# A change to a kernel

A Trainium2 kernel in raw Bass for eight cores. Each change is traced through the code before it is run; then its result is given, and at the end why.

## The inputs

From the reference program:

~~~python
D_MODEL = 1024
BATCH = 2
SEQ = 8192
DEPTH = 2
DEC_BATCH = 16
DEC_SEQ = 2048
PAST_LEN = 128
POOL_WIDTH = D_MODEL
N_POOL_GROUPS = 4
POOL_GROUP = POOL_WIDTH // N_POOL_GROUPS
POOL_WINDOWS = (2, 4, 8, 16)
CONV_WIDTH = D_MODEL
CONV_K = 3
IN_COLS = POOL_WIDTH + 3 * CONV_WIDTH + 2 * D_MODEL
FFN_HIDDEN = ((8 * D_MODEL // 3 + 255) // 256) * 256
EPS = 1e-6
kernel_name = "hybrid_pool_shortconv_encoder"
def setup_inputs(seed: int = 0) -> dict:
    key = jax.random.key(seed)
    ks = jax.random.split(key, 16)
    f32 = jnp.float32
    x_prompt = jax.random.normal(ks[0], (BATCH, SEQ, D_MODEL), f32)
    x_sample = jax.random.normal(ks[1], (DEC_BATCH, DEC_SEQ, D_MODEL), f32)
    w_in = jax.random.normal(ks[2], (DEPTH, D_MODEL, IN_COLS), f32) * D_MODEL ** -0.5
    pool_w = jax.random.normal(ks[3], (DEPTH, N_POOL_GROUPS, POOL_GROUP, POOL_GROUP), f32) * POOL_GROUP ** -0.5
    pool_scale = 1.0 + 0.1 * jax.random.normal(ks[4], (DEPTH, POOL_WIDTH), f32)
    conv_w = jax.random.normal(ks[5], (DEPTH, CONV_K, CONV_WIDTH), f32) * CONV_K ** -0.5
    w_out = jax.random.normal(ks[6], (DEPTH, D_MODEL, D_MODEL), f32) * D_MODEL ** -0.5
    w_ffn_gate = jax.random.normal(ks[7], (DEPTH, D_MODEL, FFN_HIDDEN), f32) * D_MODEL ** -0.5
    w_ffn_up = jax.random.normal(ks[8], (DEPTH, D_MODEL, FFN_HIDDEN), f32) * D_MODEL ** -0.5
    w_ffn_down = jax.random.normal(ks[9], (DEPTH, FFN_HIDDEN, D_MODEL), f32) * FFN_HIDDEN ** -0.5
    g_pre_mix = 1.0 + 0.05 * jax.random.normal(ks[10], (DEPTH, D_MODEL), f32)
    g_post_mix = 1.0 + 0.05 * jax.random.normal(ks[11], (DEPTH, D_MODEL), f32)
    g_pre_ffn = 1.0 + 0.05 * jax.random.normal(ks[12], (DEPTH, D_MODEL), f32)
    g_post_ffn = 1.0 + 0.05 * jax.random.normal(ks[13], (DEPTH, D_MODEL), f32)
    return {"x_prompt": x_prompt, "x_sample": x_sample, "w_in": w_in, "pool_w": pool_w,
            "pool_scale": pool_scale, "conv_w": conv_w, "w_out": w_out, "w_ffn_gate": w_ffn_gate,
            "w_ffn_up": w_ffn_up, "w_ffn_down": w_ffn_down, "g_pre_mix": g_pre_mix,
            "g_post_mix": g_post_mix, "g_pre_ffn": g_pre_ffn, "g_post_ffn": g_post_ffn}
~~~

## The kernel

This version passes the check below. Parts that the changes do not touch are left out, as marked.

~~~python
import contextlib
import numpy as np
import concourse.bass as bass
import concourse.mybir as mybir
from concourse.bass_utils import run_bass_kernel_spmd
F32 = mybir.dt.float32
BF16 = mybir.dt.bfloat16
AF = mybir.ActivationFunctionType
ALU = mybir.AluOpType
NCORES = 8
D = 1024
KC = 8
FF = 2816
JC = 22
DEPTH = 2
PAD = 8
HALO = 16
SEG = 2048
UW = SEG + 2 * HALO
BLK = 516
BLK_HALF = BLK // 2
JH = JC // 2
JW = JH * 128
WX = BLK + 2 * PAD
WIN = (2, 4, 8, 16)
EPS = 1e-6
CB_MASK = 128
CB_CORR = 130
NCONST = CB_CORR + 2 * 4 * 16
RING = 17152
NW = 20
NCV = 8
NSG = 5
NSQ = 3
PS = 5
SEQ = ((0, 1), (0, 5), (0, 2), (0, 6), (0, 4), (1, 1), (0, 7), (1, 6), (1, 5), (0, 3), (1, 2), (1, 7), (1, 4), (2, 1),
       (2, 6), (2, 5), (1, 3), (2, 2), (2, 7), (2, 4), (3, 1), (3, 6), (3, 5), (2, 3), (3, 7), (3, 2), (3, 4), (3, 3))
ON = {2: 1, 7: 6, 3: 5}
QUARTER = {1: 1, 2: 2, 4: 3}
NSUM = 4
AMID = 6
SUM_AT = {5: 0, 6: 1, 7: 2, 3: 3}
QCUT = ((0, 512), (512, 1024), (1024, JW))
QPER = (1, 2, 3, 3, 3) + 6 * (2,)
HGRP = {1: 0, 2: 1, 3: 2, 5: 3, 6: 4, 7: 5, 4: 6}
NSLOT = 7 * JH + 1
UNIT = {"vc": 2048, "gb": 3072, "cs": 1024, "od": 1024, "gu": 2048, "dd": JW, "dc": JW, "pt": 2048, "pw": 512}
FULL = {"vc": KC, "gb": KC, "od": KC, "gu": JC, "dc": 2 * KC}
AC_OF = {"wo": 0, "pp": 0, "x2": 1, "dn": 2}
RS_OF = {"wo": 0, "dn": 0, "pp": 1, "nd": 1, "x2": 1}
def _phases():
    out = []
    for l in range(DEPTH):
        for u in range(3):
            if u == 2 and l == 0:
                ws, a = [516] * 4, -PAD
            else:
                ws, a = [512] * 4, 0
            for i, w in enumerate(ws):
                out.append((l, u, i == 0, i == len(ws) - 1, a, w))
                a += w
    return out
PH = _phases()
NPH = len(PH)
def halves(w):
    return 1 if w <= 512 else 2
class Order:
    def __init__(self, plan):
        self.steps = []
        self.num = {}
        self.count = {}
        self.plan = plan
        self.asked = []
        self.units = []
        self.unit_of = {}
        self.freed = {}
        self.next_unit = 0
        self.head = 0
        self.room = RING
        self.live = []
        self.spans = []
        self.copied = {}
        self.sem_total = {}
        self.bank_next = 0
        self.tenant = [None] * 8
        self.bank = {}
        self.before = {}
        self.sg_next = 0
        self.sg = {}
        self.sg_before = {}
        self.sg_user = [None] * NSG
        self.sq_next = 0
        self.sq = {}
        self.sq_before = {}
        self.sq_user = [None] * NSQ
        self.ac_user = [None] * 3
        self.ac_before = {}
        self.rs_user = [None] * 2
        self.rs_before = {}
        self.waiting = []
        self.credit = None
        self.todo = ([(k, i) for k in ("vc", "gb", "od", "gu") for i in range(FULL[k])]
                     + [("dc", c) for c in range(4)])
        self.chunks = [(l, c, i) for l in range(DEPTH) for c in range(4) for i in range(3)]
        self.chunk_of = {}
        self.n_chunk = 0
        self.chunks_before = {}
        self.converting = False
        self.body()
    def put(self, kind, *key):
        self.steps.append((kind, *key))
    def counted(self, kind, *key):
        self.count[kind] = self.count.get(kind, 0) + 1
        self.num[(kind, *key)] = self.count[kind]
        self.steps.append((kind, *key))
    def load(self, kind, l, i, use, off=0, nel=None, keep=True):
        nel = nel or UNIT[kind]
        u = len(self.asked)
        self.asked.append((kind, l, i, off, nel, keep))
        self.unit_of[use] = u
        if self.plan is not None:
            self.pump()
            if u >= self.next_unit:
                raise RuntimeError(f"ring too small at unit {u}")
        return u
    def release(self, u, kind, *key):
        self.freed[u] = (kind, *key)
        if self.plan is not None:
            self.pump()
    def pump(self):
        while self.next_unit < len(self.plan) and self.issue():
            pass
# ... lines 133 to 173 left out
    def take(self, kind, *key, n=1):
        b = self.bank_next
        if b + n > 8:
            b = 0
        self.bank_next = (b + n) % 8
        me = (kind, *key)
        self.bank[me] = b
        self.before[me] = [self.tenant[b + h] for h in range(n)]
        for h in range(n):
            self.tenant[b + h] = me
    def group(self, kind, *key, n=1, mm=8, main=True):
        self.take(kind, *key, n=n)
        for h in range(n):
            if main:
                self.tick(mm, n)
            if h == n - 1:
                self.counted(kind, *key, h)
                self.num[(kind, *key)] = self.num[(kind, *key, h)]
            else:
                self.put(kind, *key, h)
    def defer(self, nmm, steps, tag):
        self.waiting.append([nmm, list(steps), tag])
    def run_step(self):
        it = self.waiting[0]
        f = it[1].pop(0)
        if f is not None:
            f()
        if not it[1]:
            self.waiting.pop(0)
    def drain(self, tag):
        while any(it[2] == tag for it in self.waiting):
            self.run_step()
    def tick(self, nmm, parts=1):
        if self.credit is None:
            q = max(1, nmm // 8)
            while self.waiting and self.waiting[0][0] <= 0 and q > 0:
                self.run_step()
                q -= 1
            for it in self.waiting:
                it[0] -= nmm
            return
        self.credit += nmm / (8 * parts)
        while self.waiting and self.waiting[0][0] <= 0 and self.credit >= 1:
            self.run_step()
            self.credit -= 1
        self.credit = min(self.credit, 1)
        for it in self.waiting:
            it[0] -= nmm / parts
    def take_sg(self, *user):
        self.sg[user] = self.sg_next
        self.sg_before[user] = self.sg_user[self.sg_next]
        self.sg_user[self.sg_next] = user
        self.sg_next = (self.sg_next + 1) % NSG
    def take_sq(self, *user):
        self.sq[user] = self.sq_next
        self.sq_before[user] = self.sq_user[self.sq_next]
        self.sq_user[self.sq_next] = user
        self.sq_next = (self.sq_next + 1) % NSQ
    def take_rs(self, *user):
        self.rs_before[user] = self.rs_user[RS_OF[user[0]]]
        self.rs_user[RS_OF[user[0]]] = user
    def square(self, name, p, k):
        if k > 0:
            self.take_sq(name, p, k)
        else:
            self.ac_before[name, p] = self.ac_user[AC_OF[name]]
            self.ac_user[AC_OF[name]] = (name, p)
        self.counted("sq_" + name, p, k)
    def norm(self, name, p, w):
        self.group("nm", name, p, n=halves(w), main=False)
        self.take_rs(name, p)
        self.counted("rstd", name, p)
    def prep_direct(self, p):
        self.take("nd", p, n=2)
        for k in range(KC):
            self.take_sq("nd", p, k)
            self.counted("sq_nd", p, k)
            self.counted("nd", p, k)
        self.num["nd", p] = self.num["nd", p, KC - 1]
        self.take_rs("nd", p)
        self.counted("rstd", "nd", p)
        for k in range(KC):
            self.counted("hm", p, k)
    def prep_squares(self, p):
        return [lambda: self.put("edge", p)] + [(lambda k=k: self.square("pp", p, k)) for k in range(KC)]
    def prep_steps(self, p):
        w = PH[p][5] + 2 * PAD
        return ([None] * 3 + [lambda: self.norm("pp", p, w)] + [None] * 2
                + [(lambda k=k: self.counted("hm", p, k)) for k in range(KC)])
    def precompute(self, l, g):
        ut = self.load("pt", l, g, ("pt", l, g))
        up = self.load("pw", l, g, ("pw", l, g))
        for kp in range(4):
            self.group("pt", l, g, kp, main=False)
            self.counted("pt_copy", l, g, kp)
        self.release(ut, "pt", l, g, 3)
        self.release(up, "pt", l, g, 3)
        n = self.sem_total.get(("wc", g % 2), 0) + 16
        self.sem_total["wc", g % 2] = n
        self.copied["cs", l, g] = ("wc", g % 2, n)
        self.put("wc", l, g)
    def convert(self, *after):
        if self.todo and self.converting:
            k, i = self.todo.pop(0)
            q = self.count.get("convert", 0)
            n = 16 * (q // NCV + 1)
            self.counted("convert", k, i, after)
            if k == "dc":
                for m in QUARTER.values():
                    self.copied["dc", 1, 4 * i + m] = ("cv", q % NCV, n)
            else:
                self.copied[k, 1, i] = ("cv", q % NCV, n)
    def weight_sums(self, p, i):
        per = QPER[p] if p < len(QPER) else 0
        for n in range(per):
            if i == 9 * n + 1:
                self.chunk_of[p, n] = self.n_chunk
                self.put("q_load", self.n_chunk, p)
                self.n_chunk += 1
            if i == 9 * n + 9:
                self.counted("q_sum", self.chunk_of[p, n])
            if i == 9 * n + 11:
                q = self.chunk_of[p, n]
                self.put("q_store", q)
                l, c, part = self.chunks[q]
                if part == 2:
                    for m in SUM_AT.values():
                        self.copied["dd", l, NSUM * c + m] = ("wq", 0, 16 * (q + 1))
    def front(self, p, c, un, fresh=True, pre=None):
        l = PH[p][0]
        self.chunks_before[p, c] = self.n_chunk
        self.group("v", p, c, n=2)
        self.counted("cv_copy", p, c)
        self.group("c", p, c, n=2)
        self.counted("cv_mul", p, c)
        if fresh:
            self.release(un, "c", p, c)
        if pre is not None:
            self.precompute(0, pre)
        if p < 2:
            self.group("u", p, c, n=2)
        else:
            un = self.load("cs", l, c // 2, ("cs", p, c), (c % 2) * 1024)
            self.group("u", p, c, n=2)
        self.counted("up_copy", p, c)
        if p > 1:
            self.release(un, "u", p, c)
        self.counted("conv", p, c)
        self.counted("window", p, c)
    def gates(self, p, c, un, fresh=True, hook=None):
        n = halves(PH[p][5])
        if hook:
            for kind in ("ga", "gb", "b"):
                self.group(kind, p, c, n=n)
            hook()
        else:
            self.group("ga", p, c, n=n)
        self.take_sg("ga", p, c)
        self.counted("sig", "ga", p, c)
        self.counted("gate_y", p, c)
        if not hook:
            self.group("gb", p, c, n=n)
        self.take_sg("gb", p, c)
        self.counted("sig", "gb", p, c)
        if not hook:
            self.group("b", p, c, n=n)
        if fresh:
            self.release(un, "b", p, c)
        self.counted("mix", p, c)
        if c % 2 == 0:
            self.convert("mix", p, c)
    def mixer(self, p):
        l = PH[p][0]
        for c in range(KC + 1):
            if c < KC:
                self.front(p, c, self.load("vc", l, c, ("vc", p, c)))
            if c > 0:
                self.gates(p, c - 1, self.load("gb", l, c - 1, ("gb", p, c - 1)))
    def chain_mix(self, p):
        def first():
            self.norm("wo", p, PH[p][5])
        def step(k):
            if k < KC:
                self.counted("om_mul", p, k)
                self.counted("x_add", p, k)
            if k >= 2:
                if p == 0:
                    self.counted("sq_x0", p, k - 2)
                else:
                    self.square("x2", p, k - 2)
        def second():
            self.norm("x2", p, PH[p][5])
        def store():
            if p < NPH - 1:
                self.put("x_store", p)
        def done():
            if p + 2 < NPH:
                self.put("x_load", p + 2)
        adds = [(lambda k=k: step(k)) for k in range(KC + 2)]
        norm = ([second, None, None] + [(lambda k=k: self.counted("hf", p, k)) for k in range(KC)] + [None] * 4 + [done])
        if p < 2:
            return [first, None, None] + adds + [store, None, None], norm
        return [first, None, None] + [f for a in adds for f in (a, None)] + [store], norm
    def chain_ffn(self, p):
        def first():
            self.norm("dn", p, PH[p][5])
        def step(k):
            self.counted("of_mul", p, k)
            if p == NPH - 1:
                self.counted("x_last", p, k)
            elif k % 2 == 1:
                self.put("y_add", p, k // 2)
        return [first, None, None] + [(lambda k=k: step(k)) for k in range(KC)]
    def w_out(self, p):
        l, w = PH[p][0], PH[p][5]
        for c in range(KC):
            un = self.load("od", l, c, ("od", p, c))
            self.group("wo", p, c, n=halves(w))
            self.release(un, "wo", p, c)
            self.counted("om_copy", p, c)
            self.square("wo", p, c)
        adds, norm = self.chain_mix(p)
        if p < 2:
            self.defer(40 if p else 8, adds + norm, ("m", p))
        else:
            self.defer(40, adds, ("m", p))
            return norm
    def gate_up(self, p, amid=False):
        l, w = PH[p][0], PH[p][5]
        norm = []
        self.drain(("m", p))
        for i, j in enumerate(j for q in range(JH) for j in (q, q + JH)):
            un = self.load("gu", l, j, ("gu", p, j), keep=p > 3 or j % 3 == p - 1)
            self.group("g", p, j, n=halves(w))
            self.group("up", p, j, n=halves(w))
            self.release(un, "up", p, j)
            self.take_sg("g", p, j)
            self.counted("sig", "g", p, j)
            if i in (3, 10, 17):
                self.convert("up", p, j)
            self.counted("glu", p, j)
            if p >= PS:
                self.counted("hs1" if j < JH else "hs2", p, j % JH)
            self.weight_sums(p, i)
            if amid and i == AMID:
                self.drain(("s", p + 2))
                norm = self.w_out(p + 1)
        if amid:
            self.defer(0, norm, ("m", p + 1))
    def down(self, p):
        l, w = PH[p][0], PH[p][5]
        self.drain(("f", p - 1))
        if p < PS:
            for c in range(KC):
                us = []
                for h in range(2):
                    i = 4 * (c % 4) + ((1, 2), (0, 3))[c // 4][h]
                    us.append(self.load("dc", 0, i, ("dc", p, c, h), keep=p > 3 or i % 3 == p - 1))
                self.group("dc", p, c, n=halves(w), mm=JC)
                for un in us:
                    self.release(un, "dc", p, c)
                self.counted("of_copy", p, c)
                self.square("dn", p, c)
                self.weight_sums(p, JC + c)
        else:
            squares = []
            for i, (c, m) in enumerate(SEQ):
                if m in QUARTER:
                    un = self.load("dc", l, 4 * c + QUARTER[m], ("dn", p, c, m))
                else:
                    un = self.load("dd", l, NSUM * c + SUM_AT[m], ("dn", p, c, m))
                if m == 1:
                    self.take_sg("t", p, c)
                    self.take_sg("v", p, c)
                if m not in ON:
                    self.take("dn", p, c, m)
                self.tick(JH, 2)
                self.counted("dn", p, c, m)
                self.release(un, "dn", p, c, m)
                if m in (1, 2):
                    self.counted("part_a", p, c, m)
                elif m in (6, 3):
                    self.counted("part_v", p, c, m)
                elif m == 7:
                    for q in (7, 5, 4) if ("dn", p, c, 4) in self.num else (7, 5):
                        self.counted("part_v", p, c, q)
                elif m == 4 and ("dn", p, c, 7) in self.num:
                    self.counted("part_v", p, c, 4)
                if ("part_v", p, c, 4) in self.num and (2 * c, i) not in squares and all(x[0] != 2 * c for x in squares):
                    squares.append((2 * c, i))
                if m == 3:
                    squares.append((2 * c + 1, i))
                for q, at in squares:
                    if at == i - 2:
                        self.square("dn", p, q)
                if i % 3 == 0 and i < 22:
                    self.weight_sums(p, JC + i // 3)
            for q, at in squares:
                if at > len(SEQ) - 3:
                    self.square("dn", p, q)
        self.defer(40, self.chain_ffn(p), ("f", p))
    def first_two(self):
        self.put("x_load", 0)
        self.put("x_load", 1)
        unit = {}
        both = (7, 6, 5, 4)
        seq = [(b, c) for c in both for b in range(2)] + [(0, 3), (0, 2), (0, 1), (0, 0)]
        tail = [(1, 3), (1, 2), (1, 1), (1, 0)]
        def front(b, c):
            if ("vc", c) not in unit:
                unit["vc", c] = self.load("vc", 0, c, ("vc", b, c))
            self.unit_of["vc", b, c] = unit["vc", c]
            done = b == 1 or c not in both
            self.front(b, c, unit["vc", c], done, c // 2 if b == 0 and c % 2 == 1 else None)
            if done:
                del unit["vc", c]
        def gates(b, c, hook=None):
            if ("gb", c) not in unit:
                unit["gb", c] = self.load("gb", 0, c, ("gb", b, c))
            self.unit_of["gb", b, c] = unit["gb", c]
            done = b == 1 or c not in both
            self.gates(b, c, unit["gb", c], done, hook)
            if done:
                del unit["gb", c]
        unit["vc", 7] = self.load("vc", 0, 7, ("vc", 0, 7))
        self.prep_direct(0)
        self.put("scales")
        for v, (b, c) in enumerate(seq):
            if v == 1:
                gates(0, 7, lambda: self.prep_direct(1))
# ... lines 504 to 537 left out
    def __init__(self, engine):
        self.e = engine
        self.had = {}
    def wait_ge(self, sem, value):
        if self.had.get(sem.name, 0) < value:
            self.had[sem.name] = value
            self.e.wait_ge(sem, value)
def window_levels(o0, o1, g):
    lev = WIN[g].bit_length() - 1
    far = [1 << max(0, i - 1) for i in range(lev)]
    lo, hi = [o0] * lev, [o1] * lev
    for i in range(lev - 2, -1, -1):
        lo[i] = lo[i + 1] - far[i + 1]
        hi[i] = hi[i + 1] + far[i + 1]
    return [(lo[i], hi[i], 1 if i == 0 else far[i], 0 if i == 0 else far[i]) for i in range(lev)]
def window_edges(p):
    return [side for side in (0, 1) if PH[p][2 + side]]
def build_nc():
    nc = bass.Bass("TRN2", target_bir_lowering=False)
    xin = nc.dram_tensor("xin", [NPH // 2, 128, KC * WX], F32, kind="ExternalInput").ap()
    cst = nc.dram_tensor("cst", [128, NCONST], F32, kind="ExternalInput").ap()
    wvc = nc.dram_tensor("wvc", [DEPTH, KC, 128, 2048], F32, kind="ExternalInput").ap()
    wgb = nc.dram_tensor("wgb", [DEPTH, KC, 128, 3072], F32, kind="ExternalInput").ap()
    wpt = nc.dram_tensor("wpt", [DEPTH, 4, 128, 2048], F32, kind="ExternalInput").ap()
    pwd = nc.dram_tensor("pwd", [DEPTH, 4, 128, 512], F32, kind="ExternalInput").ap()
    wod = nc.dram_tensor("wod", [DEPTH, KC, 128, 1024], F32, kind="ExternalInput").ap()
    wgu = nc.dram_tensor("wgu", [DEPTH, JC, 128, 2048], F32, kind="ExternalInput").ap()
    wqd = nc.dram_tensor("wqd", [DEPTH, 4, 4, 128, JW], F32, kind="ExternalInput").ap()
    yout = nc.dram_tensor("yout", [3, 128, KC, SEG], F32, kind="ExternalOutput").ap()
    x1 = nc.dram_tensor("x1", [3, 128, KC, UW], F32, kind="Internal").ap()
    wcs = nc.dram_tensor("wcs", [DEPTH, 4, 128, 2048], BF16, kind="Internal").ap()
    full = {"vc": wvc, "gb": wgb, "od": wod, "gu": wgu, "dc": wqd.rearrange("l c q p n -> l (c q) p n"), "pt": wpt, "pw": pwd}
    half = {k: nc.dram_tensor("h" + k, [DEPTH, n, 128, UNIT[k]], BF16, kind="Internal").ap()
            for k, n in FULL.items()}
    half["dd"] = nc.dram_tensor("hdd", [DEPTH, 4 * NSUM, 128, JW], BF16, kind="Internal").ap()
    first_pass = Order(None)
    order = Order(first_pass.asked)
    steps, num, units = order.steps, order.num, order.units
    with contextlib.ExitStack() as es:
        def sb(name, shape, dt):
            return es.enter_context(nc.sbuf_tensor(name, shape, dt))
# ... lines 579 to 584 left out
        hid = sb("hid", [128, NSLOT, BLK_HALF], BF16)
# ... lines 586 to 600 left out
        ps = es.enter_context(nc.psum_tensor("ps", [128, 8 * 512], F32))
        stage = of_t[:, :, :].bitcast(BF16)
        hid_flat = hid[:, :, :].rearrange("p j n -> p (j n)")
        hid_c = hid_flat[:, 0:JC * BLK].rearrange("p (j n) -> p j n", j=JC)
        hm1 = hid_flat[:, 0:KC * WX].rearrange("p (k n) -> p k n", k=KC)
        m0 = hid_c[:, 9:9 + KC, :]
        def hslot(m, q):
            return HGRP[m] * JH + q
        def hpair(first, second, w):
            return hid[:, first:second + 1:second - first, 0:w]
        def sem(name):
            return es.enter_context(nc.semaphore(name))
# ... lines 613 to 617 left out
        begun, cv_done, conv_step, window_step, mix_step = (
            sem("begun"), sem("cv_done"), sem("conv_step"), sem("window_step"), sem("mix_step"))
        glu_step, om_scaled, hf_made, of_scaled = (
            sem("glu_step"), sem("om_scaled"), sem("hf_made"), sem("of_scaled"))
        first_summed, halves_summed, part_summed = sem("first_summed"), sem("halves_summed"), sem("part_summed")
        hm_made, edges_done, squared_v, x_added_v, x_last_v = (
# ... lines 624 to 640 left out
        T_UP, T_A, T_B, T_CV, T_YB = (0, 1), 2, 3, (4, 5), (6, 7)
# ... lines 642 to 680 left out
        def bank_freed(tenant):
# ... lines 682 to 701 left out
            if kind == "g":
                return glu_step, 2 * num["glu", *key] - 1
            if kind == "up":
                return glu_step, 2 * num["glu", *key]
            if kind == "nm":
                return rstd_step, 2 * num["rstd", *key] - 1
            return rstd_step, 2 * num["rstd", "nd", *key] - 1
        def part_done(p, c, m):
            if m in (1, 2):
                return part_copied, num["part_a", p, c, m]
            return part_summed, num["part_v", p, c, m]
        def of_whole(p, k):
            if p < PS:
                return [(out_step, out_steps["of_copy", p, k])]
            if k < 4:
                return [part_done(p, k, 2), part_done(p, k, 3)]
            return [part_done(p, k - 4, max((4, 5), key=lambda m: num["part_v", p, k - 4, m]))]
        def sg_freed(user):
            if user[0] == "t":
                return part_done(*user[1:], 3)
            if user[0] == "v":
                return of_whole(user[1], user[2] + 4)[0]
            if user[0] == "g":
                return glu_step, 2 * num["glu", *user[1:]]
            return mix_step, 3 * num["mix", *user[1:]]
        def sq_freed(user):
            if user[0] == "nd":
                return made["nd"], num[user]
            return sum_added, sum_adds["sq_" + user[0], *user[1:]]
        def ac_freed(user):
            return sum_added, sum_adds["sq_" + user[0], user[1], KC - 1]
        def rs_freed(user):
            name, p = user
            if name == "wo":
                return om_scaled, num["om_mul", p, KC - 1]
            if name == "x2":
                return hf_made, num["hf", p, KC - 1]
            if name == "dn":
                return of_scaled, num["of_mul", p, KC - 1]
            return hm_made, num["hm", p, KC - 1]
        def hm_all(p):
            return made["b"], num["b", p, 0 if p < 2 else KC - 1]
        def mixed(p):
            return mix_step, 3 * num["mix", p, 0 if p < 2 else KC - 1]
        def x_updated(p, k):
            if (p, k) in x_add_v:
                return x_added_v, x_add_v[p, k]
            return x_added, x_add_p[p, k]
        def x_arrived(p, k):
            if p < 2:
                step = (2, 4)[p]
                return x_first[p, k // step * step], 16
            return x_in[p % 2], 16 * (p // 2)
        def squared_by(s):
            return (squared, squares[s]) if s[2] % 2 == 0 or s[1] == 1 else (squared_v, squares[s])
        def T(i, lo, hi):
            return tm[:, i, lo:hi]
        def cc(i):
            return cs[:, i:i + 1]
        def pv(b, n, w):
            if n == 1:
                return ps[:, b * 512:b * 512 + w]
            return ps[:, b * 512:(b + n) * 512].rearrange("p (t n) -> p t n", t=n)[:, :, 0:w]
        def bank(*tenant, w):
            n = len(order.before[tenant])
            return pv(order.bank[tenant], n, w // n)
        def sv(ap, n):
            return ap if n == 1 else ap.rearrange("p (t n) -> p t n", t=n)
        def wt(u, off, w=128):
            q = (units[u]["pos"] + off) % RING
            return ring[:, q:q + w]
        def hm_of(p):
            return hm1 if p == 1 else hm_t
        def m_of(p):
            return m0 if p == 0 else m_t
        def quarter_sums(n):
            return tm[:, 4:6, :].bitcast(BF16).rearrange("p t (h n) -> p (t h) n", h=2)[:, :, 0:n]
        def staged(l, g):
            if l == 0:
                return stage[:, g * 2:g * 2 + 2, 0:1024]
            return m_t[:, g % 2 * 4:g % 2 * 4 + 4, :].rearrange(
                "p k n -> p (k n)")[:, 0:2048].rearrange("p (h n) -> p h n", h=2)
        def tensor_program(e):
            pe = Engine(e)
            def bank_ready(tenant, h):
                former = order.before[tenant][h]
                if former is not None:
                    pe.wait_ge(*bank_freed(former))
            def weights_ready(u):
                pe.wait_ge((w_cast if units[u]["cast"] else w_in)[u % NW], units[u]["at"])
            for s in steps:
                kind = s[0]
                if kind in ("v", "c", "u", "ga", "gb", "b"):
                    p, c, h = s[1:]
                    l, ow = PH[p][0], PH[p][5]
                    src = hm_of(p)
                    if kind in ("v", "c"):
                        u, off = order.unit_of["vc", p, c], 0 if kind == "v" else 1024
                        lo, w = PAD - 2, (ow + 4) // 2
                    elif kind == "u":
                        u, off = (None if p < 2 else order.unit_of["cs", p, c]), 0
                        lo, w = 0, (ow + 2 * PAD) // 2
                    else:
                        u, off = order.unit_of["gb", p, c], {"ga": 0, "gb": 1024, "b": 2048}[kind]
                        lo, w = PAD, ow // halves(ow)
                    n = len(order.before[kind, p, c])
                    fine = kind == "v" and p < 2 and c == 7
                    b = order.bank[kind, p, c] + h
                    bank_ready((kind, p, c), h)
                    if u is not None:
                        weights_ready(u)
                    else:
                        pe.wait_ge(pt_copied, num["pt_copy", 0, c // 2, 3])
                    if not fine:
                        pe.wait_ge(hm_made, num["hm", p, KC - 2])
                    for k in range(KC):
                        if fine or k == KC - 1:
                            pe.wait_ge(hm_made, num["hm", p, k])
                        lhs = wt(u, off + k * 128) if u is not None else stage[:, c, k * 128:k * 128 + 128]
                        mm = e.matmul(pv(b, 1, w), lhsT=lhs, rhs=src[:, k, lo + h * w:lo + h * w + w],
                                      start=(k == 0), stop=(k == KC - 1))
                    if h == n - 1:
                        mm.then_inc(made[kind], 1)
                elif kind == "pt":
                    l, g, kp, _ = s[1:]
                    ut, up = order.unit_of["pt", l, g], order.unit_of["pw", l, g]
                    b = order.bank["pt", l, g, kp]
                    bank_ready(("pt", l, g, kp), 0)
                    weights_ready(ut)
                    weights_ready(up)
                    for q in range(2):
                        for i in range(2):
                            mm = e.matmul(ps[:, b * 512 + q * 256:b * 512 + q * 256 + 256],
                                          lhsT=wt(ut, i * 1024 + (2 * kp + q) * 128), rhs=wt(up, i * 256, 256),
                                          start=(i == 0), stop=(i == 1))
                    mm.then_inc(made["pt"], 1)
                elif kind == "wo":
                    p, c, h = s[1:]
                    ow = PH[p][5]
                    n = halves(ow)
                    w = ow // n
                    u = order.unit_of["od", p, c]
                    bank_ready(("wo", p, c), h)
                    weights_ready(u)
                    pe.wait_ge(*mixed(p))
                    for k in range(KC):
                        mm = e.matmul(pv(order.bank["wo", p, c] + h, 1, w), lhsT=wt(u, k * 128),
                                      rhs=m_of(p)[:, k, h * w:h * w + w], start=(k == 0), stop=(k == KC - 1))
                    if h == n - 1:
                        mm.then_inc(made["wo"], 1)
                elif kind in ("g", "up"):
                    p, j, h = s[1:]
                    ow = PH[p][5]
                    n = halves(ow)
                    w = ow // n
                    u, off = order.unit_of["gu", p, j], 0 if kind == "g" else 1024
                    bank_ready((kind, p, j), h)
                    weights_ready(u)
                    pe.wait_ge(hf_made, num["hf", p, KC - 2])
                    for k in range(KC):
                        if k == KC - 1:
                            pe.wait_ge(hf_made, num["hf", p, k])
                        mm = e.matmul(pv(order.bank[kind, p, j] + h, 1, w), lhsT=wt(u, off + k * 128),
                                      rhs=hf_t[:, k, h * w:h * w + w], start=(k == 0), stop=(k == KC - 1))
                    if h == n - 1:
                        mm.then_inc(made[kind], 1)
                elif kind == "dc":
                    p, c, h = s[1:]
                    ow = PH[p][5]
                    n = halves(ow)
                    w = ow // n
                    us = [order.unit_of["dc", p, c, i] for i in range(2)]
                    bank_ready(("dc", p, c), h)
                    weights_ready(us[0])
                    weights_ready(us[1])
                    pe.wait_ge(glu_step, 2 * num["glu", p, JC - 3])
                    for j in range(JC):
                        if j == JC - 2:
                            pe.wait_ge(glu_step, 2 * num["glu", p, JC - 1])
                        mm = e.matmul(pv(order.bank["dc", p, c] + h, 1, w), lhsT=wt(us[j // JH], j % JH * 128),
                                      rhs=hid_c[:, j, h * w:h * w + w], start=(j == 0), stop=(j == JC - 1))
                    if h == n - 1:
                        mm.then_inc(made["dc"], 1)
                elif kind == "dn":
                    p, c, m = s[1:]
                    w = PH[p][5] // 2
                    u = order.unit_of["dn", p, c, m]
                    if m in ON:
                        pe.wait_ge(*part_done(p, c, ON[m]))
                    else:
                        bank_ready(("dn", p, c, m), 0)
                    weights_ready(u)
                    if m == 1:
                        pe.wait_ge(glu_step, 2 * num["glu", p, JH - 1])
                    elif m == 5:
                        pe.wait_ge(first_summed, num["hs1", p, JH - 1])
                    elif m in (2, 3):
                        pe.wait_ge(glu_step, 2 * num["glu", p, JC - 1])
                    else:
                        pe.wait_ge(halves_summed, 2 * num["hs2", p, JH - 1])
                    for q in range(JH):
                        mm = e.matmul(pv(order.bank["dn", p, c, ON.get(m, m)], 1, w), lhsT=wt(u, q * 128),
                                      rhs=hid[:, hslot(m, q), 0:w], start=(m not in ON and q == 0),
                                      stop=(q == JH - 1), skip_group_check=True)
                    mm.then_inc(made["dn"], 1)
                elif kind == "nm":
                    name, p, h = s[1:]
                    ow = PH[p][5]
                    b = order.bank["nm", name, p] + h
                    bank_ready(("nm", name, p), h)
                    if name == "x2" and p == 0:
                        for k in range(KC):
                            pe.wait_ge(squared, squares["sq_x0", 0, k])
                            mm = e.matmul(pv(b, 1, ow), lhsT=ones[:, :], rhs=hf_t[:, k, 0:ow],
                                          start=(k == 0), stop=(k == KC - 1))
                        mm.then_inc(made["nm"], 1)
                    else:
                        w = ow + 2 * PAD if name == "pp" else ow
                        n = halves(w)
                        w //= n
                        pe.wait_ge(sum_added, sum_adds["sq_" + name, p, KC - 1])
                        mm = e.matmul(pv(b, 1, w), lhsT=ones[:, :], rhs=sumt[name][:, h * w:h * w + w],
                                      start=True, stop=True)
                        if h == n - 1:
                            mm.then_inc(made["nm"], 1)
                elif kind == "nd":
                    p, k = s[1:]
                    w = (PH[p][5] + 2 * PAD) // 2
                    if k == 0:
                        pe.wait_ge(begun, 3)
                        bank_ready(("nd", p), 0)
                        bank_ready(("nd", p), 1)
                    pe.wait_ge(*squared_by(("sq_nd", p, k)))
                    for i in range(2):
                        mm = e.matmul(pv(order.bank["nd", p] + i, 1, w), lhsT=ones[:, :],
                                      rhs=sqt[order.sq["nd", p, k]][:, i * w:i * w + w],
                                      start=(k == 0), stop=(k == KC - 1))
                    mm.then_inc(made["nd"], 1)
        def scalar_program(e):
            act = Engine(e)
            def square(name, p, k, src, w, n, s):
                if k == 0:
                    if order.ac_before[name, p] is not None:
                        act.wait_ge(*ac_freed(order.ac_before[name, p]))
                    dst = acct[name]
                else:
                    if order.sq_before[name, p, k] is not None:
                        act.wait_ge(*sq_freed(order.sq_before[name, p, k]))
                    dst = sqt[order.sq[name, p, k]]
                e.activation(out=sv(dst[:, 0:w], n), in_=src, func=AF.Square).then_inc(squared, 1)
            for s in steps:
                kind = s[0]
                if kind == "cv_copy":
                    p, c = s[1:]
                    f = num[s]
                    cw = PH[p][5] + 4
                    act.wait_ge(made["v"], num["v", p, c])
                    if f > 2:
                        act.wait_ge(conv_step, 2 * (f - 2))
                    if order.chunks_before[p, c]:
                        act.wait_ge(q_stored, 16 * order.chunks_before[p, c])
                    e.activation(out=sv(T(T_CV[(f - 1) % 2], PAD - 2, PAD - 2 + cw), 2), in_=bank("v", p, c, w=cw),
                                 func=AF.Copy).then_inc(cv_copied, 1)
                elif kind == "up_copy":
                    p, c = s[1:]
                    f = num[s]
# ... lines 968 to 1045 left out
                elif kind in ("om_copy", "of_copy"):
# ... lines 1047 to 1059 left out
                    e.activation(out=sv(dst[:, c, 0:ow], halves(ow)), in_=bank(what, p, c, w=ow),
                                 func=AF.Copy).then_inc(out_step, 1)
                elif kind == "sq_dn" and s[1] >= PS:
                    p, i = s[1:]
                    k = i // 2 + (4 if i % 2 == 0 else 0)
# ... lines 1065 to 1154 left out
        def vector_program(e):
# ... lines 1156 to 1158 left out
            for s in steps:
# ... lines 1160 to 1193 left out
                elif kind == "window":
# ... lines 1195 to 1203 left out
                    cur = up
                    for i, (lo, hi, d0, d1) in enumerate(window_levels(o0, o1, g)):
                        nx = (T_A, T_B)[i % 2]
                        if n_windows:
# ... lines 1208 to 1223 left out
                elif kind == "mix":
# ... lines 1225 to 1243 left out
                    e.tensor_tensor(out=m_of(p)[:, c, 0:ow], in0=ga[:, 0:ow], in1=gb[:, 0:ow],
                                    op=ALU.add).then_inc(mix_step, 1)
                elif kind == "glu":
                    p, j = s[1:]
                    ow = PH[p][5]
                    n = halves(ow)
                    tmp = sv(sgt[order.sg["g", p, j]][:, 0:ow], n)
                    dve.wait_ge(sig_step, 3 * num["sig", "g", p, j])
                    e.tensor_tensor(out=tmp, in0=bank("g", p, j, w=ow), in1=tmp, op=ALU.mult).then_inc(glu_step, 1)
                    dve.wait_ge(made["up"], num["up", p, j])
                    dve.wait_ge(glu_step, 2 * num[s] - 1)
                    if p == 0:
                        dve.wait_ge(*hm_all(1))
                        dve.wait_ge(made["wo"], num["wo", 0, KC - 1])
                    elif p <= PS:
                        dve.wait_ge(made["dc"], num["dc", p - 1, KC - 1])
                    else:
                        dve.wait_ge(made["dn"], num["dn", p - 1, 3, 3])
                    if p < PS:
                        e.tensor_tensor(out=sv(hid_c[:, j, 0:ow], n), in0=bank("up", p, j, w=ow), in1=tmp,
                                        op=ALU.mult).then_inc(glu_step, 1)
                    else:
                        w = ow // 2
                        q = j % JH
                        if j < JH:
                            if p > PS or q > 0:
                                dve.wait_ge(halves_summed, 2 * num["hs2", *((p, q - 1) if q else (p - 1, JH - 1))])
                            dst = hpair(hslot(1, q), NSLOT - 1, w)
                        else:
                            dst = hpair(hslot(2, q), hslot(3, q), w)
                        src = bank("up", p, j, w=ow)
                        e.tensor_tensor(out=dst, in0=src if n == 2 else sv(src, 2), in1=sv(tmp if n == 1 else
                                        sgt[order.sg["g", p, j]][:, 0:ow], 2), op=ALU.mult).then_inc(glu_step, 1)
                elif kind == "hs1":
                    p, q = s[1:]
                    w = PH[p][5] // 2
                    dve.wait_ge(glu_step, 2 * num["glu", p, q])
                    e.tensor_tensor(out=hid[:, hslot(5, q), 0:w], in0=hid[:, NSLOT - 1, 0:w],
                                    in1=hid[:, hslot(1, q), 0:w], op=ALU.subtract).then_inc(first_summed, 1)
                elif kind == "hs2":
                    p, q = s[1:]
                    w = PH[p][5] // 2
                    dve.wait_ge(glu_step, 2 * num["glu", p, q + JH])
                    dve.wait_ge(first_summed, num["hs1", p, q])
                    b22 = hid[:, hslot(3, q):hslot(3, q) + 1, 0:w].broadcast_to([128, 2, w])
# ... lines 1289 to 1371 left out
                elif kind == "hf":
# ... lines 1373 to 1376 left out
                    if p > 0:
                        dve.wait_ge(made["up"], num["up", p - 1, JC - 1])
                    e.scalar_tensor_tensor(out=hf_t[:, k, 0:ow], in0=x_ts[p % 2][:, k, PAD:PAD + ow],
                                           scalar=cc(PH[p][0] * 64 + 16 + k), in1=rst["x2"][:, 0:ow], op0=ALU.mult,
# ... lines 1381 to 1545 left out
        def _(e):
            sync_program(e)
        @block.gpsimd
        def _(e):
            gpsimd_program(e)
        @block.tensor
        def _(e):
            tensor_program(e)
        @block.scalar
        def _(e):
            scalar_program(e)
        @block.vector
        def _(e):
            vector_program(e)
    return nc
def _fm(a):
    kk = a.shape[0] // 128
    return np.ascontiguousarray(a.reshape(kk, 128, a.shape[1]).transpose(1, 0, 2)).reshape(128, kk * a.shape[1])
def _vec(v):
    return np.ascontiguousarray(v.reshape(KC, 128).T)
def _prep_weights(w_in, pool_w, w_out, w_ffn_gate, w_ffn_up, w_ffn_down):
# ... lines 1567 to 1570 left out
    wod = np.empty((DEPTH, KC, 128, 1024), np.float32)
    wgu = np.empty((DEPTH, JC, 128, 2048), np.float32)
    wqd = np.empty((DEPTH, 4, 4, 128, JW), np.float32)
    for l in range(DEPTH):
        for c in range(KC):
            c0 = c * 128
            def sec(i):
                return _fm(w_in[l][:, i * 1024 + c0:i * 1024 + c0 + 128])
# ... lines 1579 to 1583 left out
        for g in range(4):
            wpt[l, g] = _fm(np.ascontiguousarray(w_in[l][:, g * 256:(g + 1) * 256].T))
            pwd[l, g] = _fm(pool_w[l][g])
        for j in range(JC):
            wgu[l, j] = np.concatenate([_fm(w_ffn_gate[l][:, j * 128:(j + 1) * 128]),
                                        _fm(w_ffn_up[l][:, j * 128:(j + 1) * 128])], axis=1)
    return wvc, wgb, wpt, pwd, wod, wgu, wqd
def _prep_consts(core, pool_scale, conv_w, g_pre_mix, g_post_mix, g_pre_ffn, g_post_ffn):
# ... lines 1592 to 1604 left out
    for kind in range(2):
        left = kind == 0 or part == 0
        right = kind == 0 or part == 3
        for g, wdw in enumerate(WIN):
            half = wdw // 2
            base = CB_CORR + (kind * 4 + g) * 16
# ... lines 1611 to 1620 left out
def kernel(x_prompt, x_sample, w_in, pool_w, pool_scale, conv_w, w_out, w_ffn_gate, w_ffn_up,
# ... lines 1622 to 1629 left out
    for core in range(NCORES):
        ph = [q for q in PH if q[0] == 0]
        xin = np.zeros((len(ph), 128, KC * WX), np.float32)
        for u in range(3):
# ... lines 1634 to 1638 left out
            blk = blk.T.reshape(KC, 128, UW).transpose(1, 0, 2)
            for p, (_, pu, _, _, a, w) in enumerate(ph):
                if pu == u:
                    w += 2 * PAD
# ... lines 1643 to 1651 left out
    for core in range(NCORES):
# ... lines 1653 to 1662 left out
~~~

## The check

Each version is built for the chip and then run in the instruction-level simulator with its race detector on. The run must end, and the outputs must be finite and agree with the reference within bounds. A version can fail by a data race, a semaphore race, a deadlock, NaN or inf, wrong values, a read of memory that it has not written, or a refusal by the build. The simulator fills memory that was never written with NaN and refuses most reads of bytes that still belong to an earlier tile. The race detector takes semaphore waits and drains, with what follows from them, as order. Queue order serves between TensorE's matmuls and transposes, except in the row-tile case below; on another engine it does not order a compute instruction's write after an earlier compute instruction's read, whatever the distance. It also counts as data races, when nothing orders them, two engines on one PSUM bank and 32-partition quadrant, reads included; two matmuls from different row tiles of one tiling mode into one bank and quadrant; and two Pool instructions in which different Q7 cores both read or both write the same 16 partitions, the cores being counted from each operand's start partition. A wait on an engine's compute instruction covers its earlier compute instructions. Most reads of SBUF or PSUM bytes last written under another tensor's name are refused, padding included.

## Change 1, to the kernel above

~~~diff
--- before.py
+++ after.py
@@ -32,7 +32,7 @@
 NCV = 8
 NSG = 5
 NSQ = 3
-PS = 5
+PS = 6
 SEQ = ((0, 1), (0, 5), (0, 2), (0, 6), (0, 4), (1, 1), (0, 7), (1, 6), (1, 5), (0, 3), (1, 2), (1, 7), (1, 4), (2, 1),
        (2, 6), (2, 5), (1, 3), (2, 2), (2, 7), (2, 4), (3, 1), (3, 6), (3, 5), (2, 3), (3, 7), (3, 2), (3, 4), (3, 3))
 ON = {2: 1, 7: 6, 3: 5}
@@ -41,7 +41,7 @@
 AMID = 6
 SUM_AT = {5: 0, 6: 1, 7: 2, 3: 3}
 QCUT = ((0, 512), (512, 1024), (1024, JW))
-QPER = (1, 2, 3, 3, 3) + 6 * (2,)
+QPER = 12 * (2,)
 HGRP = {1: 0, 2: 1, 3: 2, 5: 3, 6: 4, 7: 5, 4: 6}
 NSLOT = 7 * JH + 1
 UNIT = {"vc": 2048, "gb": 3072, "cs": 1024, "od": 1024, "gu": 2048, "dd": JW, "dc": JW, "pt": 2048, "pw": 512}
@@ -286,13 +286,13 @@
     def weight_sums(self, p, i):
         per = QPER[p] if p < len(QPER) else 0
         for n in range(per):
-            if i == 9 * n + 1:
+            if i == 13 * n + 1:
                 self.chunk_of[p, n] = self.n_chunk
                 self.put("q_load", self.n_chunk, p)
                 self.n_chunk += 1
-            if i == 9 * n + 9:
+            if i == 13 * n + 9:
                 self.counted("q_sum", self.chunk_of[p, n])
-            if i == 9 * n + 11:
+            if i == 13 * n + 12:
                 q = self.chunk_of[p, n]
                 self.put("q_store", q)
                 l, c, part = self.chunks[q]
@@ -340,7 +340,7 @@
         if fresh:
             self.release(un, "b", p, c)
         self.counted("mix", p, c)
-        if c % 2 == 0:
+        if 0 < c < 7:
             self.convert("mix", p, c)
     def mixer(self, p):
         l = PH[p][0]
@@ -409,7 +409,7 @@
             self.release(un, "up", p, j)
             self.take_sg("g", p, j)
             self.counted("sig", "g", p, j)
-            if i in (3, 10, 17):
+            if i == 2:
                 self.convert("up", p, j)
             self.counted("glu", p, j)
             if p >= PS:
~~~

### Trace

1. The hunks.
 - `PS = 5` becomes `PS = 6`: phase 5 takes the full `dc` down projection, so `hid`, the `dc`/`dn` banks, `of_t`, and the units `dc`, `dd` are touched.
 - `QPER` becomes `12 * (2,)`: chunks per phase; this touches `q_load`, `q_sum`, `q_store`, the `wq` counts.
 - `weight_sums`: the points move from 9n+1, 9n+9, 9n+11 to 13n+1, 13n+9, 13n+12.
 - `gates`: converts after c in 1..6 instead of 0, 2, 4, 6; the `cv` semaphores.
 - `gate_up`: one convert at i = 2 instead of three at 3, 10, 17.

2. Phases. `_phases` gives 2·3·4 = 24. Phases 0..3 are u=0, 4..7 u=1 (width 512), 8..11 u=2 of layer 0 (width 516), and 12 onward is layer 1. Phase 5 is thus layer 0, width 512, one half per bank. The `dc` branch names layer 0 literally (`self.load("dc", 0, i, ...)`), and every p < 6 is layer 0, so no layer error arises.

3. Are all weights that phase 5 now asks for available? For c = 0, i takes 1 and 2; for c = 4, i takes 0 and 3; c = 1 gives 5 and 6; c = 7 gives 12 and 15. All sixteen `dc` units are used. `keep=p > 3 or i % 3 == p - 1` marks i%3 = 0, 1, 2 in phases 1, 2, 3, so every residue has had its phase by 3. Phase 4 has the identical request. How `issue` uses `keep` is left out; the request pattern for phase 5 equals that of phase 4, with two live units of 1408 elements each against `RING = 17152`.

4. Does `hid` change layout safely? Phase 5 writes `hid_c[:, j, 0:512]`. Its `glu` takes `elif p <= PS` and waits on `made["dc"]` of phase 4's c = 7, which exists. The matmul reads after `glu_step` of j = 19 and finally 21; the visiting order is 0, 11, 1, 12, ..., 10, 21. Is `JC - 3` = 19 enough for j up to 19? Column j = 10 is visited second to last (i = 20), after 19 (i = 17), whereas the read of j = 10 comes before the wait for 21.

5. That needs the lines again. The wait for 19 covers `glu` number i = 17, hence j = 0..8 and 11..19. Visits 18 to 21 are j = 9, 20, 10, 21. Reads of j = 9 and 10 occur before the second wait. However, `num["glu", p, JC - 3]` is a count of the visits, and they have this order: `for q in range(JH) for j in (q, q + JH)`. So j = 9 and 10 look unguarded by `glu_step`. Two facts bear on this. The wait precedes the group by a full `bank_ready(("dc", p, c), h)`: eight banks rotate, and visits 18 to 21 use the last eight banks g, up, g, up, ... The first `dc` tenant therefore takes the bank of the g of visit 18 unless another group came between, and `bank_freed` for g is `2 * glu - 1`.

6. That bank wait for g of visit 18 covers only the first operation of `glu` 18, not the write of j = 9. This is a question about the unchanged matmul loop, run for phases 0..4 with the same widths, and phase 5 adds one more instance. Groups between `gate_up` and `down` may also take banks: `self.drain(("f", p - 1))` and deferred `norm` steps call `group("nm", ...)`. With two halves at phase 5? `halves(512)` is 1. The kernel passed with phase 4 having the same order: same halves, same drain, same `dc` code. Does phase 5 differ in bank offset? The offset alters which tenant is replaced only by rotation, and a one-bank sequence replaces the eighth former bank wherever it starts.

7. So the protection of j = 9 and 10 must be found. If one or more `nm` groups came between, the first `dc` would take a later bank: up of 18, freed at `2 * glu`, covers j = 9. j = 10 needs visit 20, four banks later. The printed lines do not show more groups, except that the drain and the deferred chain are hidden in timing. The second idea: `weights_ready` gives nothing. Correction to step 4: the sequence `for i, j in enumerate(j for q in range(JH) for j in (q, q + JH))` is as read, and the wait value is therefore lower than the last reads.8. A further order does stand in print. After an `amid` `gate_up`, `self.defer(0, norm, ("m", p + 1))` puts `second` at the head of that deferred chain. `group` calls `take` for `dc`, then `tick`, which may place the `nm` of `x2` before the `dc` step on the tensor queue. That `nm` waits on `sum_added` for the last square of phase p+1, which follows late vector or scalar work. Whether this covers `glu` of j = 10 depends on left-out engine programs. Phases 4 and 5 have equal width, path and printed schedule after the change, so the change itself shows no new gap here. The item stays an open risk, not a finding.

9. First split phase. Phase 6 has `p >= PS`: `glu` waits on `made["dc"]` of phase 5, c = 7, written since 5 < 6. For j < 11 at q = 0, `p > PS or q > 0` is false, so no absent `hs2` of phase 5 is named; at q = 1 it names `hs2` 6, 0. Phase 7 waits on `num["dn", 6, 3, 3]`, made by the last entry of `SEQ`. `of_whole(5, k)` gives the `of_copy` count, consistent with `p < PS`. No key is missing in the printed lines.

10. Do the sums reach phase 6? `chunks` has 24 entries. Old total 1+2+3+3+3+12 = 24; new total 12·2 = 24. Layer 0 owns chunks 0..11: phases 0..5 take two each, so chunk 11 is phase 5's second, stored at i = 25. The first `dd` load comes in phase 6's down. Chunk 23 falls in phase 11 at i = 25, before phase 12's down. This closes with `self.copied["dd", l, NSUM * c + m] = ("wq", 0, 16 * (q + 1))`.

11. Are all points reached? n = 0: 1, 9, 12; n = 1: 14, 22, 25. `gate_up` supplies 0..21. For p < 6, `JC + c` gives 22..29. For p ≥ 6, `JC + i // 3` at i = 0, 3, ..., 21 gives 22..29; 22 comes at i = 0 and 25 at i = 9. Each is met once. Load 14 now follows store 12, where formerly load 10 preceded store 11, so the staging overlap shrinks.

12. Could a front stall on a pending chunk? Sums lie in `tm[:, 4:6, :]`, which is `T_CV`, and `cv_copy` waits for `16 * order.chunks_before`. Phases 0 and 1 formerly finished stores by i = 20 in `gate_up`; now the second ends at 25 in `down`. A front between the two would wait on a later store. Phase 1's fronts precede `w_out(1)`, and `glu` of phase 0 waits on `hm_all(1)`, so they precede `gate_up(0)`. Phase 2's mixer position is in the left-out `body`; formerly phases 2..4 already stored at 27 and 29, so they span that boundary. Nothing printed puts a front there for 0 or 1.

13. Converts. Formerly 4 + 3 = 7 per phase, now c = 1..6 plus i = 2, also 7. The list has 8+8+8+22+4 = 50, so the pace holds and a mixer carries more. `after` names ("mix", p, c), counted just before, or ("up", p, 1), grouped just before. `cv` slot q % 8 and count 16·(q // 8 + 1) are unchanged; the reuse wait is in left-out `gpsimd_program`. No phase holds eight converts.

14. Weighing. Chunk totals, layer boundary, `PS` keys and convert pace all close. The riskiest new access is phase 5's `hid_c` use followed by phase 6's slot writes, closed by `dve.wait_ge(made["dc"], num["dc", p - 1, KC - 1])`. The open points are the left-out order of phases 0 to 2 and the j = 9 and 10 guard. The forecast is a pass.

Verdict before the run: it passes the check (chance of passing: 78 in 100).

### Result

The version failed with a data race.

~~~text
RaceCondition: Single-core race (core 0)
READ(hid) without proper synchronization with prior op WRITE(hid) which is DVE instruction #1045, but this READ is only synchronized with DVE instructions through #1041.
Prior Instruction I-59560 : DVE TensorTensor out=[dt.bfloat16@hid_set+5160:[[20124, 128], [1, 512]]] in=[dt.float32@ps_set+1024:[[4096, 128], [1, 512]], dt.float32@sg2_set:[[516, 128], [1, 512]]] op=AluOpType.mult  update:S[glu_step]++1
Current Instruction I-16689 :  PE Matmult out=[dt.float32@ps_set+2560:[[4096, 128], [1, 512]]] in=[dt.bfloat16@hid_set+5160:[[20124, 128], [1, 512]], dt.bfloat16@ring_set+14592:[[17152, 128], [1, 128]]] start_tensor_calc=False stop_tensor_calc=False tile_size=(128, 128) tile_position=(0, 0) 
~~~

## Trying a fix

Steps 5 to 7 found it: the read at hid+5160 = 10 * 516 is column j = 10, written by DVE #1045, while PE is ordered only through #1041. `PS = 6` adds that loop. The first wait must name visit 20, `JH - 1`, independently of bank rotation.

~~~diff
--- before.py
+++ after.py
@@ -875,5 +875,5 @@
                     weights_ready(us[0])
                     weights_ready(us[1])
-                    pe.wait_ge(glu_step, 2 * num["glu", p, JC - 3])
+                    pe.wait_ge(glu_step, 2 * num["glu", p, JH - 1])
                     for j in range(JC):
                         if j == JC - 2:
~~~

Visit 20 is j = 10, so its count covers every column except 21, and the kept wait for `JC - 1` covers that one. No deadlock is added: the same group already waits for the later visit 21. No count or space total changes. The remaining risk is a second fault in the left-out programs, from the moved chunk points, the shifted converts or phase 5's new path, which the race may have hidden. Chance of passing: 80 in 100.

The patched version passed the check.

The run confirms that waiting for place 20 closes the race and that the check finds no second fault behind it; the patched version was not run on a chip. The wait orders a little more than the reads need: columns 0 to 8 now also wait for places up to 20, where other columns are made. "The first wait must name visit 20" is too strong: moving the second wait to before column 9 would also cover it. That phase 5 held the failing read is likely, not printed.

## Why change 1 failed

A counter wait covers an element only if the count reaches the place where it was made. `gate_up` makes the columns interleaved, while `for j in range(JC)` reads them in numerical order. The rule is the code's own. The printed lines do not show what shielded phases 0 to 4 before the change; an `nm` group in between is only a candidate. On a chip nothing printed orders this read either; the Trainium skill's architecture page calls unsynchronised concurrent access a real hazard, so stale data is possible.

The trace in hindsight. Step 8 went wrong, and step 14 repeated it. Step 8 said "the change itself shows no new gap here", resting on phases 4 and 5 having "equal width, path and printed schedule". That comparison could not carry the verdict: whatever shielded phases 0 to 4 was not shown to shield phase 5. Step 6 leaned on the same comparison.

Steps 5 to 7 already held what was needed to forecast a failure: two reads that the counter wait does not cover, and a bank wait that, by the printed groups alone, is too weak for them. The report names only column 10; the loop reads column 9 just before it, and that read was not refused, so some wait, its source not shown, probably covered it. What protected phases 0 to 4 is not printed. Step 14 also called phase 5's `hid_c` use followed by phase 6's slot writes the riskiest access, although the read inside phase 5 was the open one. The patched version names the missing column in the first wait and leaves that later handover as it was.

Step 12 misread the old points: in phases 2 to 4, 27 was a sum, and the stores stood at 11, 20 and 29. That slip does not touch the race.

To carry over. When a change sends another phase through a loop guarded by one counter, compare the order in which elements are produced with the order in which they are read; an uncovered read needs a wait that covers it, not the passing of a sibling phase.
